# A change to a kernel

A Trainium2 kernel in Tile. Each change is traced through the code before it is run; then its result is given, and at the end why.

## The inputs

From the reference program:

~~~python
D_MODEL = 1024
BATCH = 1
SEQ = 512
DEPTH = 2
GRID_W = 64
CTX_LEN = 256
HEAD_DIM = 128
ROPE_THETA = 10000.0
EPS = 1e-6
NEG_INF = -1e30
RET_HEADS = 4
RET_DK = HEAD_DIM
RET_DV = HEAD_DIM
RET_WIDTH = RET_HEADS * RET_DV
RET_CHUNK = 128
ATT_Q_HEADS = 4
ATT_KV_HEADS = 2
ATT_GROUP = ATT_Q_HEADS // ATT_KV_HEADS
ATT_WIDTH = ATT_Q_HEADS * HEAD_DIM
ATT_KV_WIDTH = ATT_KV_HEADS * HEAD_DIM
WINDOW = 128
ATT_BLOCK = 128
EVEN_SPLITS = (RET_WIDTH, 2 * RET_WIDTH, 3 * RET_WIDTH, 4 * RET_WIDTH, 4 * RET_WIDTH + ATT_WIDTH, 4 * RET_WIDTH + ATT_WIDTH + ATT_KV_WIDTH)
EVEN_IN = 4 * RET_WIDTH + ATT_WIDTH + 2 * ATT_KV_WIDTH
EVEN_OUT = RET_WIDTH + ATT_WIDTH
HG_DK = 128
HG_HEADS = D_MODEL // HG_DK
HG_DV = D_MODEL // HG_HEADS
HG_FWIDTH = HG_HEADS * HG_DK
HG_VWIDTH = HG_HEADS * HG_DV
HG_CHUNK = 16
ODD_SPLITS = (HG_FWIDTH, 2 * HG_FWIDTH, 3 * HG_FWIDTH, 3 * HG_FWIDTH + HG_VWIDTH)
ODD_IN = 3 * HG_FWIDTH + 2 * HG_VWIDTH
MOE_GROUPS = 4
MOE_TOP_K = 2
~~~

The reference program's inputs, by name, type and shape:

~~~text
x: float32 [1, 512, 1024]
c: float32 [1, 1024]
ctx: float32 [1, 256, 1024]
c_ctx: float32 [1024]
ada_w: float32 [2, 1024, 6144]
ada_b: float32 [2, 6144]
norm_w: float32 [2, 2, 1024]
final_norm_w: float32 [1024]
ev_w_in: float32 [1, 1024, 3072]
ev_w_out: float32 [1, 1024, 1024]
ret_decay_raw: float32 [1, 2, 4]
att_sink: float32 [1, 4]
od_w_in: float32 [1, 1024, 5120]
od_w_out: float32 [1, 1024, 1024]
hg_lb_logits: float32 [2, 1024]
hg_norm_w: float32 [1, 128]
moe_wg: float32 [2, 1024, 4]
moe_bg: float32 [2, 4]
moe_we: float32 [2, 4, 1024, 8]
moe_be: float32 [2, 4, 8]
moe_w1: float32 [2, 32, 1024, 512]
moe_w3: float32 [2, 32, 1024, 512]
moe_w2: float32 [2, 32, 512, 1024]
~~~

## The kernel

This version passes the check below. Parts that the changes do not touch are left out, as marked.

~~~python
import math
from contextlib import ExitStack
import numpy as np
import concourse.bass as bass
import concourse.tile as tile
from concourse import mybir
F32 = mybir.dt.float32
F16 = mybir.dt.float16
BF = mybir.dt.bfloat16
I32 = mybir.dt.int32
AF = mybir.ActivationFunctionType
ALU = mybir.AluOpType
AX = mybir.AxisListType
PSUM = bass.MemoryType.PSUM
DRAM = bass.MemoryType.DRAM
D = 1024
NCTX = 256
NX = 512
NT = 768
SCALE = 128 ** -0.5
EPS = 1e-6
NE = 32
CAP = 96
NOV = 16
NCOL = NE + NOV
NF = 8
BIG = 1.0e6
WS = 2.0 ** 10
HS = 2.0 ** 5
YS = (2.0 ** 4, 2.0 ** 2)
UN = 1.0 / (WS * HS)
QS = 2.0 ** 4
PS = 2.0 ** 10
CONST_COLS = {}
def const_arrays():
    out = {}
    def put(group, name, a):
        a = np.asarray(a, np.float32)
        parts = out.setdefault(group, [])
        CONST_COLS[name] = (group, sum(p.shape[1] for p in parts), a.shape[1])
        parts.append(a)
    p = np.arange(128)
    rows = lambda a: np.tile(np.asarray(a)[None, :], (128, 1))
# ... lines 44 to 52 left out
    col = np.tile(np.arange(64, dtype=np.float32), 8)
# ... lines 54 to 69 left out
CONSTS = const_arrays()
class Pinned:
    def __init__(s, tc, eng):
        s.tc, s.eng = tc, eng
    def __getattr__(s, name):
        return lambda *a, **k: s.tc.keep_in_program_order(getattr(s.eng, name)(*a, **k))
class Kern:
    def __init__(s, ctx, tc, A):
        s.tc, s.nc, s.A, s.ctx = tc, tc.nc, A, ctx
        s.dbg = {k[4:]: v for k, v in A.items() if k.startswith("dbg_")}
        s.tog = 0
    def dump(s, name, view_out, tile_ap):
        if name in s.dbg:
            s.nc.gpsimd.dma_start(view_out(s.dbg[name]), tile_ap)
    def copy(s, out, in_, scale=None):
        s.tog ^= 1
        if s.tog:
            s.nc.scalar.activation(out, in_, AF.Copy, scale=1.0 if scale is None else scale)
        elif scale is None:
            s.nc.vector.tensor_copy(out, in_)
        else:
            s.nc.vector.tensor_scalar(out, in_, scale, None, op0=ALU.mult)
    def pool(s, name, bufs=1, side=None, psum=False):
        kw = dict(space=PSUM) if psum else {}
        return s.tc.tile_pool(name=name, bufs=bufs, side=side, reuse_waits="tile", **kw)
    def wtile(s, name):
        s.wn += 1
        r = s.rings[s.wn % len(s.rings)]
        return r.tile([128, 2048], F32, tag="w", name=name)
    def wload(s, views, shape, name="w", raw=None):
        t = s.wtile(name) if raw is None else raw
        if len(shape) == 1:
            v = t[:, :shape[0]]
# ... lines 103 to 111 left out
    def wsplit(s, views, shape, pool, name="ws", raw=None, v=None, late=False):
# ... lines 113 to 115 left out
        hi = pool.tile([128, 2048], F16, tag=name + "h", name=name + "h").rearrange("p (a b) -> p a b", a=a)
        lo = pool.tile([128, 2048], F16, tag=name + "l", name=name + "l").rearrange("p (a b) -> p a b", a=a)
# ... lines 118 to 124 left out
    def mm(s, ps, lhsT, rhs, first, last):
        return s.nc.tensor.matmul(ps, lhsT, rhs, start=first, stop=last)
    def pace(s, ins, after, wait=True):
        cl = mybir.DependencyClass.Sync if wait else mybir.DependencyClass.NoSync
        s.tc.add_manual_dep(ins.ins, after.ins.name, mybir.DependencyInfo(cl, mybir.DependencyReason.DATA), reason="pace")
    def mm3(s, ps, L, R, f, first, last):
        fl, fr = f
        s.mm(ps, fl(L[0]), fr(R[0]), first, False)
        s.mm(ps, fl(L[0]), fr(R[1]), False, False)
        return s.mm(ps, fl(L[1]), fr(R[0]), False, last)
    def build(s):
        nc, tc, A, ctx = s.nc, s.tc, s.A, s.ctx
        s.const = ctx.enter_context(s.pool("const"))
        s.rings = [ctx.enter_context(s.pool("ring", bufs=4, side="right"))]
        s.wn = 0
        s.dram = ctx.enter_context(tc.tile_pool(name="dram", bufs=1, space=DRAM))
        s.small = ctx.enter_context(s.pool("small", bufs=3))
        s.xres = s.dram.tile([NT, D], F32, name="xres")
        s.xmid = [s.dram.tile([NT, D], F32, name=f"xmid{i}") for i in range(2)]
        s.h2d = [s.dram.tile([NT, D], F32, name=f"h2d{i}") for i in range(2)]
        s.yd = [s.dram.tile([2 * NT, D], F32, name=f"yd{i}") for i in range(2)]
        s.modd = [[s.dram.tile([8, 512], F32, name=f"modd{l}_{g}") for g in range(3)] for l in range(2)]
# ... lines 147 to 153 left out
    def cload(s, group, pool, q):
        n = CONSTS[group].shape[1]
        t = pool.tile([128, n], F32, name="c" + group)
        q.dma_start(t, s.A[group])
        for k, (g, o, w) in CONST_COLS.items():
            if g == group:
                s.C[k] = t[:, o:o + w]
    def consts(s, ps):
# ... lines 162 to 164 left out
        s.mhalf = s.const.tile([128, 8], F32, name="mhalf")
        nc.gpsimd.memset(s.mhalf, -0.5)
        rows = s.adap.tile([128, 128], F32, name="vrows")
# ... lines 168 to 176 left out
        s.vfm = s.const.tile([128, 128], F32, name="vfm")
        t = ps.tile([128, 512], F32, tag="g", name="vps")
        nc.tensor.transpose(t[:, :128], rows, s.ident)
        nc.vector.tensor_copy(s.vfm, t[:, :128])
        s.cT = s.adap.tile([128, 8, 2, 16], F32, name="cT")
        sc = s.adap.tile([128, 16], F32, name="silc")
# ... lines 183 to 186 left out
    def ada(s, l, g, ps):
        nc, A = s.nc, s.A
        def rows(dst, src, n):
            for j in range(n):
                nc.gpsimd.dma_start(dst[32 * j:32 * j + 32], src[:, j * 512:(j + 1) * 512].to_broadcast([32, 512]))
        ab = s.adap.tile([128, 512], F32, name="adab")
        rows(ab, A["ada_b"][l:l + 1, 2048 * g:2048 * g + 2048], 4)
        if g == 2:
            nb = s.adap.tile([128, 512], F32, name="adan")
            rows(nb, A["norm_w"][l, 1:2], 2)
        pt = ps.tile([128, 512], F32, tag="a", name="adaps")
# ... lines 198 to 203 left out
        m = s.adap.tile([128, 512], F32, name="modr")
        nc.vector.tensor_tensor(m, pt, ab, op=ALU.add)
        if g == 0:
            t = ps.tile([128, 512], F32, tag="a", name="modt")
            for cb in range(4):
                nc.tensor.transpose(t[:, cb * 128:(cb + 1) * 128], m[:, cb * 128:(cb + 1) * 128], s.ident)
            fm = s.const.tile([128, 2, 2, 8], F32, name=f"modfm{l}")
            tv = t.rearrange("p (cb part j r) -> p part j cb r", cb=4, part=2, j=2)
            nw = s.small.tile([128, 8], F32, name="nwh", bufs=1)
# ... lines 213 to 220 left out
        else:
# ... lines 222 to 224 left out
            t = ps.tile([128, 512], F32, tag="a", name="modt")
# ... lines 226 to 228 left out
            s.modr[l][g] = s.const.tile([128, 2 - l, 8], F32, name=f"modr{l}{g}")
# ... lines 230 to 232 left out
    def ada_half(s, hf, ps):
        nc, A = s.nc, s.A
        ab = s.adap.tile([128, 512], F32, tag=("adab", "adan")[hf], name="adah")
# ... lines 236 to 239 left out
        pt = ps.tile([128, 512], F32, tag="a", name="adaps")
        src = A["ada_w"][0, :, :2048].rearrange("(q k p) (a b n) -> q b p k a n", k=2, p=128, a=2, b=2)
        for q in range(4):
            w = s.wtile("adaw").rearrange("p (k a n) -> p k a n", k=2, a=2)
            for k in range(2):
                nc.sync.dma_start(w[:, k], src[q, hf, :, k])
# ... lines 246 to 250 left out
        m = s.adap.tile([128, 512], F32, tag="modr", name="modh")
        nc.vector.tensor_tensor(m, pt, ab, op=ALU.add)
        t = ps.tile([128, 512], F32, tag="a", name="modt")
        for cb in range(4):
            s.ada_end = nc.tensor.transpose(t[:, cb * 128:(cb + 1) * 128], m[:, cb * 128:(cb + 1) * 128], s.ident)
        if hf == 0:
            s.modfm[0] = s.const.tile([128, 2, 2, 8], F32, name="modfm0")
            s.nwh = s.small.tile([128, 8], F32, name="nwh", bufs=1)
# ... lines 259 to 261 left out
        u = s.small.tile([128, 2, 4, 2], F32, name="adau", bufs=2)
# ... lines 263 to 269 left out
    def ada_steps(s, ps, groups):
        for l, g in groups:
            yield from s.ada(l, g, ps)
    def mod_bc(s, l, part, st, pool, tag, q=None):
        t = pool.tile([128, D], F32, tag=tag, name=tag, bufs=1)
        g, pp = divmod(part, 2)
        src = s.modd[l][g].rearrange("(j st) n -> st j n", st=2)[st:st + 1, 2 * pp:2 * pp + 2]
        (q or s.nc.gpsimd).dma_start(t.rearrange("p (j n) -> p j n", j=2), src.to_broadcast([128, 2, 512]))
        return t
    def rstd(s, xt, junk, eng=None):
        nc = s.nc
        ss = s.small.tile([128, 1], F32, name="ss", bufs=4)
        nc.scalar.activation(junk, xt, AF.Square, accum_out=ss)
        v = s.small.tile([128, 1], F32, name="vv", bufs=4)
        (eng or nc.vector).tensor_scalar(v, ss, 1.0 / D, EPS, op0=ALU.mult, op1=ALU.add)
        r = s.small.tile([128, 1], F32, name="rr", bufs=4)
        nc.gpsimd.tensor_tensor(r, v, s.mhalf[:, 0:1], op=ALU.pow)
        return r
    def transpose8(s, dst, src, ps, tag):
        for hf in range(2):
            t = ps.tile([128, 512], F32, tag=tag, name="tp")
            for c in range(4):
                k = hf * 4 + c
                s.nc.tensor.transpose(t[:, c * 128:(c + 1) * 128], src[:, k * 128:(k + 1) * 128], s.ident)
            s.copy(dst(hf), t.rearrange("p (c n) -> p c n", c=4))
    def modulate(s, l, xn, hT, ks):
        nc = s.nc
        fm = s.modfm[l]
        for st, c0, c1 in ((0, NCTX, NT), (1, 0, NCTX)):
            for k in ks:
                sc, sh = fm[:, 1, st, k:k + 1], fm[:, 0, st, k:k + 1]
                nc.scalar.activation(hT[0][:, k, c0:c1], xn[:, k, c0:c1], AF.Identity, scale=sc, bias=sh)
                nc.vector.tensor_scalar(xn[:, k, c0:c1], xn[:, k, c0:c1], sc, sh, op0=ALU.mult, op1=ALU.add)
                nc.vector.tensor_tensor(hT[1][:, k, c0:c1], xn[:, k, c0:c1], hT[0][:, k, c0:c1], op=ALU.subtract)
    def halves(s, pool, shape, name, bufs=1):
        return [pool.tile(shape, F16, tag=name + x, name=name + x, bufs=bufs) for x in "hl"]
    def split_to(s, dst, src, scale):
        s.nc.scalar.activation(dst[0], src, AF.Copy, scale=scale)
        s.nc.vector.scalar_tensor_tensor(dst[1], src, scale, dst[0], op0=ALU.mult, op1=ALU.subtract)
    def proj_fm(s, ps, w, c0, hT, t0, t1):
        p = ps.tile([128, 512], F32, tag="g", name="px")[:, :t1 - t0]
        for k in range(8):
            s.mm3(p, w, hT, (lambda a: a[:, k, c0:c0 + 128], lambda a: a[:, k, t0:t1]), k == 0, k == 7)
        return p
    def proj_tm(s, ps, hT, t, ws, n):
        p = ps.tile([128, 512], F32, tag="g", name="pv")[:, :n]
        m = 8 // len(ws)
        for k in range(8):
            s.mm3(p, hT, ws[k // m], (lambda a: a[:, k, t * 128:(t + 1) * 128], lambda a: a[:, k % m]), k == 0, k == 7)
        return p
    def even(s):
        nc, tc, A = s.nc, s.tc, s.A
        with ExitStack() as es:
            pa = es.enter_context(s.pool("ev"))
            mid, es2 = ExitStack(), ExitStack()
            psp = es.enter_context(s.pool("evps", psum=True))
            class PS:
                def tile(_, shape, dt, tag, name):
                    return psp.tile(shape, dt, tag=tag, name=name, bufs={"g": 2, "s": 3, "t": 1, "o": 1, "a": 1}[tag])
# ... lines 329 to 332 left out
            proj = ExitStack()
            pwo = es2.enter_context(s.pool("evwo", side="right"))
            hT = s.halves(proj.enter_context(s.pool("evH", side="right")), [128, 8, NT], "hT")
            pw = mid.enter_context(s.pool("evwt", bufs=2))
            stage = ExitStack()
            st_ = stage.enter_context(s.pool("evstage", bufs=2))
            xnT = st_.tile([128, 8, NT], F32, name="xnT", bufs=1)
# ... lines 340 to 344 left out
            def x_tile(i, t):
                xt = st_.tile([128, D], F32, name="xt", bufs=5)
                nc.sync.dma_start(xt, s.src_rows(0, t))
                r = s.rstd(xt, junk[:, i * D:(i + 1) * D])
                nc.vector.tensor_scalar(xt, xt, r, None, op0=ALU.mult)
                s.transpose8(lambda hf: xnT[:, hf * 4:hf * 4 + 4, t * 128:(t + 1) * 128], xt, ps, "s")
# ... lines 351 to 366 left out
            sink = s.const.tile([128, 2, 4], F32, name="sink")
            nc.sync.dma_start(sink[:, 0], A["att_sink"].to_broadcast([128, 4]))
            lg = s.const.tile([128, 8], F32, name="lg")
# ... lines 370 to 373 left out
            def rope(dst, px):
                rot = wk.tile([128, 512], F32, name="rot")
                for q in range(4):
                    o = q ^ 1
                    nc.scalar.activation(rot[32 * q:32 * q + 32], px[32 * o:32 * o + 32], AF.Copy)
                nc.vector.tensor_tensor(rot, rot, s.C["ropes"], op=ALU.mult)
                t1 = wk.tile([128, 512], F32, name="t1")
                nc.vector.tensor_tensor(t1, px, s.C["ropec"], op=ALU.mult)
                nc.vector.tensor_tensor(t1, t1, rot, op=ALU.add)
                s.split_to(dst, t1, 1.0)
            def roped(w, c0, dst):
                rope([x[:, NCTX:] for x in dst], s.proj_fm(ps, w, c0, hT, NCTX, NT))
                s.split_to([x[:, :NCTX] for x in dst], s.proj_fm(ps, w, c0, hT, 0, NCTX), UN * QS)
# ... lines 387 to 404 left out
            lgx = s.const.tile([128, 3, 4], F32, name="lgx")
# ... lines 406 to 408 left out
            dl = ph.tile([128, 896], F32, name="dl")
# ... lines 410 to 416 left out
            for h in range(4):
# ... lines 418 to 428 left out
                gt = wk.tile([128, 1280], F32, tag="gt", name="gt")
# ... lines 430 to 434 left out
                if h == 3:
                    proj.close()
                    pool = es2.enter_context(s.pool("evwo2", side="right"))
                    wo[0][0] = s.wsplit(None, [4, 512], pool, "wo00", v=s.wo_load(wov, 0, 0))
                    raws = [s.wo_load(wov, a, 1) for a in range(2)]
                    def last():
                        wo[1] = [s.wsplit(None, [4, 512], pool, f"wo{a}1", v=raws[a], late=True) for a in range(2)]
# ... lines 442 to 446 left out
    def attend(s, g, b, aq, ak, av, y, sink, wk, ps):
# ... lines 448 to 450 left out
        mx = s.small.tile([128, 2, 2], F32, name="amx")
        sb = wk.tile([128, 2, 640], F32, tag="A", name="asb")
        pc = ps.tile([128, 512], F32, tag="s", name="spc")
        for hh in range(2):
            qb = lambda a: a[:, hh, b * 128:(b + 1) * 128]
            s.mm3(pc[:, hh * 256:hh * 256 + 256], aq, ak, (qb, lambda a: a[:, g, :NCTX]), True, True)
            if nl:
                sp = ps.tile([128, 512], F32, tag="s", name="sp")
# ... lines 459 to 466 left out
        ng = s.small.tile([128, 2], F32, name="ang")
        sc = SCALE / QS ** 2
        nc.vector.scalar_tensor_tensor(ng, mx[:, :, 1], -sc, sink[:, 1, 2 * g:2 * g + 2], op0=ALU.mult, op1=ALU.min)
        es = s.small.tile([128, 2], F32, name="aes")
        nc.vector.tensor_tensor(es, ng, sink[:, 0, 2 * g:2 * g + 2], op=ALU.add)
        nc.scalar.activation(es, es, AF.Exp)
        sm = s.small.tile([128, 2, 2], F32, name="asm")
        n = nl * 128 + 256
# ... lines 475 to 480 left out
        den = s.small.tile([128, 2], F32, name="aden")
        nc.vector.tensor_tensor(den, sm[:, :, 1], es, op=ALU.add)
        if nl:
            nc.vector.tensor_tensor(den, den, sm[:, :, 0], op=ALU.add)
# ... lines 485 to 488 left out
        pt = wk.tile([128, 2, 5, 256], F16, tag="gt", name="apt")
        pt = [pt[:, 0], pt[:, 1]]
        for i0 in range(0, len(kbs), 2):
            m_ = min(2, len(kbs) - i0)
            tp = ps.tile([128, 512], F32, tag="t", name="atp")
# ... lines 494 to 498 left out
        o = ps.tile([128, 512], F32, tag="o", name="ao")
# ... lines 500 to 503 left out
    def retain(s, h, qk, v, gt, y, lg, lgx, dl, wk, ps, step, last):
        nc = s.nc
        strips = wk.tile([128, 1536], F32, tag="A", name="strips")
# ... lines 507 to 513 left out
        e1 = wk.tile([128, 2, 128], F32, name="e1", bufs=1)
# ... lines 515 to 522 left out
        for ctx_, q0, n, tiles, tag in ((0, NCTX, NX, (0, 1, 2, 3, 4, 5), "o"), (1, 0, NCTX, (0, 1), "t")):
            o = ps.tile([128, 512], F32, tag=tag, name="ro")[:, :n]
            for i, J in enumerate(tiles):
                sp = ps.tile([128, 512], F32, tag="s", name="rs")[:, :n]
# ... lines 527 to 532 left out
                a = wk.tile([128, 512], F32, name="t1")[:, :n]
                nc.vector.scalar_tensor_tensor(a, sp, SCALE / QS, d, op0=ALU.mult, op1=ALU.mult)
                a2 = [x[:, :n] for x in s.halves(wk, [128, 512], "ra", bufs=3)]
                s.split_to(a2, a, 1.0)
                s.mm3(o, v, a2, (lambda x: x[:, J, h * 128:(h + 1) * 128], lambda x: x), i == 0, i == len(tiles) - 1)
                if i % 2:
                    step()
            sq = wk.tile([128, 512], F32, name="t1")[:, :n]
            nc.scalar.activation(sq, o, AF.Square, scale=QS ** -2)
            ms = ps.tile([128, 512], F32, tag="s", name="rms")[:, :n]
# ... lines 543 to 547 left out
        for _, _, _, sq in parts:
            nc.scalar.activation(sq, sq, AF.Ln)
        for q0, n, o, sq in parts:
            nc.scalar.activation(sq, sq, AF.Exp, scale=-0.5)
            t = wk.tile([128, 512], F32, name="rot")[:, :n]
# ... lines 553 to 555 left out
    def src_rows(s, l, t):
        A = s.A
        if l == 0:
            return A["ctx"][0, t * 128:(t + 1) * 128] if t < 2 else A["x"][0, (t - 2) * 128:(t - 1) * 128]
        return s.xres[t * 128:(t + 1) * 128]
    def wo_load(s, w_out, a, b):
        wv = w_out.rearrange("(k p) n -> p k n", p=128)
        return s.wload(wv[:, a * 4:a * 4 + 4, b * 512:(b + 1) * 512], [4, 512])
    def route_prep(s, l, streams, ps, tag):
        nc, V = s.nc, s.nc.vector
        t = s.wtile("wgt")
        wge, q = [t[:, 288 * i:288 * i + 288].rearrange("p (k n) -> p k n", k=8) for i in range(2)]
        bge, red = t[:, 576:612], t[:, 612:648]
# ... lines 569 to 571 left out
        for st in streams:
            V.tensor_tensor(q, wge, s.modr[l][1][:, st][:, :, None].to_broadcast([128, 8, 36]), op=ALU.mult)
            V.tensor_reduce(red, q.rearrange("p k n -> p n k"), axis=AX.X, op=ALU.add)
            lb = ps.tile([128, 512], F32, tag=tag, name="lb")[:, :36]
            s.mm(lb, s.C["ones"], red, True, True)
            s.bgm[st] = s.const.tile([128, 36], F32, tag="bgm", name="bgm", bufs=2)
            V.scalar_tensor_tensor(s.bgm[st], lb, 128.0, bge, op0=ALU.mult, op1=ALU.add)
    def mix_out(s, l, y, yc0, wo, tiles, ks, ps, tags):
        nc, tc, A = s.nc, s.tc, s.A
        T = len(tiles)
        un = 1.0 / (WS * YS[l])
        with ExitStack() as es:
            R = s.route_state(l, T)
            with ExitStack() as es2:
# ... lines 586 to 588 left out
                wge = bp.tile([128, 8, 36], F32, name="wge")
# ... lines 590 to 592 left out
                for j, (n, b) in enumerate(order):
                    t = tiles[n]
                    i, c0, st = t - (6 - T), t * 128 - yc0, int(t < 2)
                    if b == 0:
                        if n == 0 or st != int(tiles[n - 1] < 2):
                            m2, m4, m3 = [s.mod_bc(l, part, st, bp, f"m{part}") for part in (2, 4, 3)]
                        xrs[n] = wk.tile([128, D], F32, name="oxr")
# ... lines 600 to 603 left out
                    p = ps.tile([128, 512], F32, tag=tags["po"][j % 3], name="po")
# ... lines 605 to 614 left out
                    xT = wk.tile([128, 8, 128], F32, name="oxT", bufs=1)
                    for hf in range(2):
                        tp = ps.tile([128, 512], F32, tag=tags["tp"], name="tp")
# ... lines 618 to 621 left out
                    lp = ps.tile([128, 512], F32, tag=tags["lp"], name="lp")
                    for k in range(8):
                        s.mm(lp[:, :36], xT[:, k], wge[:, k], k == 0, k == 7)
                    r = s.rstd(xr, wk.tile([128, D], BF, tag="r12", name="ojk", bufs=1))
                    h2 = wk.tile([128, D], F32, name="oh2", bufs=1)
                    nc.vector.scalar_tensor_tensor(h2, xr, r, m4, op0=ALU.mult, op1=ALU.mult)
                    hp = wk.tile([128, D], F32, name="ohp", bufs=1)
# ... lines 629 to 633 left out
    def route_state(s, l, T):
        nc = s.nc
        c = lambda shape, nm, dt=F32: s.const.tile(shape, dt, tag=nm, name=f"{nm}{l}")
        R = dict(l=l, T=T, oh=c([128, T, 2, 32], "roh"), pos=c([128, T, 2], "rpos"), gate=c([128, T, 2], "rgate"),
                 cb=c([128, 2 * T + 1, 32], "rcb", BF), tab=[])
        nc.gpsimd.memset(R["cb"][:, T], 0.0)
        if l == 0:
            s.tri = s.const.tile([128, 2, 128], BF, name="tri")
            nc.gpsimd.tensor_tensor(s.tri[:, 0], s.C["ltri"], s.ident, op=ALU.subtract)
            nc.gpsimd.memset(s.tri[:, 1], 1.0)
        s.R = R
        return R
    def route_tile(s, R, m, i, lp, r, bgm, wk, ps):
        nc, V, C = s.nc, s.nc.vector, s.C
        T = R["T"]
        oh, pos, gate, cb = R["oh"][:, i], R["pos"][:, i], R["gate"][:, i], R["cb"]
        n = [0]
        def tl(shape, dt=F32, bufs=2):
            n[0] += 1
            return wk.tile(shape, dt, name=f"r{n[0]}", bufs=bufs)
        L = tl([128, 36])
        V.scalar_tensor_tensor(L, lp[:, :36], r, bgm, op0=ALU.mult, op1=ALU.add)
        G, E = L[:, 0:4], L[:, 4:36]
# ... lines 657 to 676 left out
        pp = ps.tile([128, 512], F32, tag=R["tags"]["lp"], name="pp")[:, :32]
# ... lines 678 to 698 left out
        if m == 0:
            R["ps"] = [ps.tile([128, 512], F32, tag=t, name="tab" + t)[:, :96] for t in R["tags"]["tab"]]
# ... lines 701 to 705 left out
    def table(s, R, tp, g, n, wk, name):
# ... lines 707 to 709 left out
        z = wk.tile([128, 2, n], F32, tag="r8" if name == "m" else "tz" + name, name="tz" + name, bufs=2 if name == "m" else 1)
        V.tensor_scalar(z, tv[:, 0:2], 0.0, BIG, op0=ALU.is_equal, op1=ALU.mult)
        u = wk.tile([128, 2, n], F32, tag="r8" if name == "m" else "tu" + name, name="tu" + name, bufs=2 if name == "m" else 1)
        V.tensor_scalar(u, tv[:, 0:2], mul, s.C[half], op0=ALU.mult, op1=ALU.add)
        ix = s.const.tile([128, 2, n], I32, name=f"ix{name}{g}{R['l']}")
        V.tensor_tensor(ix, u, z, op=ALU.add)
        gt = s.const.tile([128, n], F32, name=f"gt{name}{g}{R['l']}")
        nc.scalar.activation(gt, tv[:, 2], AF.Copy)
        return ix, gt
    def tables(s, R, ps, wk):
        R["tab"] = [s.table(R, R["ps"][g], g, 32, wk, "m") for g in range(2)]
        T = R["T"]
        pp = ps.tile([128, 512], F32, tag=R["tags"]["lp"], name="cnt")[:, :32]
        s.mm(pp, s.tri[:, 1], R["cb"][:, 2 * T], True, True)
        R["tot"] = s.const.tile([128, 32], F32, tag="tot", name=f"tot{R['l']}")
        s.nc.vector.tensor_copy(R["tot"], pp)
        R["fl"] = s.const.tile([128, 32], I32, tag="fl", name=f"fl{R['l']}")
        s.nc.vector.tensor_scalar(R["fl"], R["tot"], 64.0, None, op0=ALU.is_gt)
    def overflow(s, R, mp, bank):
        nc, C = s.nc, s.C
        V = Pinned(s.tc, s.nc.vector)
        T, l = R["T"], R["l"]
        J = 2 * T
        n = [0]
        def tl(shape, dt=F32):
            n[0] += 1
            return mp.tile(shape, dt, name=f"o{n[0]}")
        def tt(o, a, b, op):
            V.tensor_tensor(o, a, b, op=op)
# ... lines 739 to 745 left out
        slot = tl([128, J])
# ... lines 747 to 761 left out
        oi = s.const.tile([128, NOV + 1], I32, name=f"oi{l}")
# ... lines 763 to 778 left out
            tt(rhs[:, :, i], o16, tv[:, :, i:i + 1].to_broadcast([128, J, NOV]), ALU.mult)
        gf = R["gate"].rearrange("p t k -> p (t k)")
        tt(rhs[:, :, 2], o16, gf[:, :, None].to_broadcast([128, J, NOV]), ALU.mult)
        R["otab"] = []
        for g, nm in enumerate(("p64", "p32")):
            sl = mp.tile([128, J, 128], F32, name="osl")
            tt(sl, C[nm][:, None, :].to_broadcast([128, J, 128]), slot[:, :, None].to_broadcast([128, J, 128]), ALU.is_equal)
            tp = bank[:, 128 + 128 * g:128 + 128 * g + 3 * NOV]
            for j in range(J):
                i = s.mm(tp, sl[:, j], rhs[:, j].rearrange("p a b -> p (a b)"), j == 0, j == J - 1)
                if j == 0:
                    s.tc.keep_in_program_order(i)
            R["otab"].append(s.table(R, tp, g, NOV, mp, f"o{g}"))
        R["oi"] = oi
    def moe(s, l):
        nc, tc, A = s.nc, s.tc, s.A
        ntok = (6, 4)[l] * 128
        w1 = A["moe_w1"][l].rearrange("e (p k) n -> e p k n", p=128)
        w3 = A["moe_w3"][l].rearrange("e (p k) n -> e p k n", p=128)
        w2 = A["moe_w2"][l].rearrange("e (k p) n -> e p k n", p=128)
        hv = [s.h2d[l][:ntok].rearrange("t (h n) -> (t h) n", h=m) for m in (2, 4)]
        yv = [s.yd[l][:2 * ntok].rearrange("t (h n) -> (t h) n", h=m) for m in (2, 4)]
        with ExitStack() as es:
            rb = es.enter_context(s.pool(f"ringb{l}", bufs=(2, 3)[l], side="right"))
            ra = es.enter_context(s.pool(f"ringa{l}", bufs=(4, 3)[l], side="right"))
            rc = es.enter_context(s.pool(f"ringc{l}", side="right"))
            ring = [ra] * (4, 3)[l] + [rb] * (2, 3)[l] + [rc]
            mp = es.enter_context(s.pool(f"moe{l}"))
            wk = es.enter_context(s.pool(f"moew{l}", bufs=2))
            pst = es.enter_context(s.pool(f"moet{l}", bufs=2, psum=True))
            psa = es.enter_context(s.pool(f"moea{l}", bufs=3, psum=True))
            pso = es.enter_context(s.pool(f"moeo{l}", psum=True))
            psy = es.enter_context(s.pool(f"moey{l}", bufs=2, psum=True))
            NG = 4
            hg = []
            for i in range(NG):
                a = mp.tile([128, 512], F32, name=f"hga{i}")
                b = mp.tile([128, 256], F32, name=f"hgb{i}")
                nc.gpsimd.memset(a, 0.0)
                nc.gpsimd.memset(b, 0.0)
                hg.append((a, b))
            scat, turn, chain, gathers = [], [0], [], []
            ahead = [-1, -1, -2, -2] + [[0, 0, 1, 1, 2, 2, 3, 3, 5, 5, 5, 5], [0, 0, 0, 1, 1, 1, 3, 3, 3, 3, 3, 3]][l]
            def columns(e):
                return [(ix[:, 0, e:e + 1], ix[:, 1, e:e + 1], gt[:, e:e + 1]) for ix, gt in s.R["tab"]]
            def gather(e, cols):
                for g, m in ((0, 2), (1, 4)):
                    i = nc.gpsimd.indirect_dma_start(
                        out=hg[e % NG][g], out_offset=None, in_=hv[g],
                        in_offset=bass.IndirectOffsetOnAxis(ap=cols[g][0], axis=0),
                        bounds_check=ntok * m - 1, oob_is_err=False)
                    if e in (0, 1):
                        tc.keep_in_program_order(i)
                    gathers.append(i)
            def scatter(yt, cols, g):
                m = (2, 4)[g]
                i = nc.gpsimd.indirect_dma_start(
                    out=yv[g], out_offset=bass.IndirectOffsetOnAxis(ap=cols[g][1], axis=0),
                    in_=yt, in_offset=None, bounds_check=2 * ntok * m - 1, oob_is_err=False)
                for j in (scat if len(scat) < 2 * NE else scat[:2 * NE - 2] + scat[2 * NE:]):
                    tc.declare_no_dep(i.ins, j.ins, reason="other rows")
                scat.append(i)
            def at(wv, e, k0, k1):
                if isinstance(e, int):
                    return wv[e, :, k0:k1]
                return wv[bass.ds(e, 1), :, k0:k1].rearrange("a p k n -> (a p) k n")
            def wdma(e, dst, src):
                x = nc.sync.dma_start(dst, src)
                if isinstance(e, int):
                    if chain:
                        s.pace(x, chain[-1], False)
                    if len(chain) < len(ahead):
                        if ahead[len(chain)] >= 0:
                            s.pace(x, s.marks[ahead[len(chain)]])
                        elif ahead[len(chain)] == -2:
                            s.pace(x, s.oxr1, True)
                    elif len(chain) < len(ahead) + 2:
                        s.pace(x, gathers[3])
                    chain.append(x)
            def load13(e):
                r = []
                for a in range(2):
                    t = ring[turn[0] % 7].tile([128, 2, 4, 512], F32, name="mw")
                    turn[0] += 1
                    for i, wv in enumerate((w1, w3)):
                        wdma(e, t[:, i], at(wv, e, 4 * a, 4 * a + 4))
                    r.append(t)
                return r
            def load2(e):
                r = [s.wtile("mw").rearrange("p (a b) -> p a b", a=2) for _ in range(2)]
                for a in range(2):
                    wdma(e, r[a], at(w2, e, 2 * a, 2 * a + 2))
                return r
            def xpose(e, g):
                n = (4, 2)[g]
                x = wk.tile([128, n, 128], F32, name="xa" if g == 0 else "xb")
                t = pst.tile([128, 512], F32, tag="t", name="xt")
                for c in range(n):
                    i = nc.tensor.transpose(t[:, c * 128:(c + 1) * 128], hg[e % NG][g][:, c * 128:(c + 1) * 128], s.ident)
                    if e < 2:
                        tc.keep_in_program_order(i)
                v = t[:, :n * 128].rearrange("p (c n) -> p c n", c=n)
                if g == 0:
                    nc.scalar.activation(x, v, AF.Copy)
                else:
                    nc.vector.tensor_copy(x, v)
                return x
            zero = mp.tile([128, 256], BF, name="zero")
            nc.gpsimd.memset(zero, 0.0)
            def when(e, work, out):
                with tc.If(flag[e] > 0) as c:
                    work()
                with c.Else():
                    s.mm(out[:, :256], zero[:, :128], zero, True, True)
            def up_a(w, x):
                pa = psa.tile([128, 512], F32, tag="a", name="pa")
                for k in range(8):
                    wt = w[k // 4][:, :, k % 4]
                    for h in range(2):
                        s.mm(pa[64 * h:64 * h + 64], x[:, k % 4, 64 * (k // 4):64 * (k // 4) + 64],
                             wt[:, :, h * 256:h * 256 + 256], k == 0, k == 7)
                return pa
            def up_b(pb, w, x):
                for k in range(8):
                    wt = w[k // 4][:, :, k % 4]
                    for q in range(4):
                        s.mm(pb[32 * q:32 * q + 32, :256], x[:, k % 2, 32 * (k // 2):32 * (k // 2) + 32],
                             wt[:, :, q * 128:q * 128 + 128], k == 0, k == 7)
            def gate(g, p, c0, n):
                nc.scalar.activation(g[:, c0:c0 + n], p[:, :n], AF.Silu)
                nc.vector.tensor_tensor(g[:, c0:c0 + n], g[:, c0:c0 + n], p[:, n:2 * n], op=ALU.mult)
            def gxpose(g):
                t = pst.tile([128, 512], F32, tag="t", name="gt")
                for c in range(3):
                    nc.tensor.transpose(t[:, c * 128:(c + 1) * 128], g[:, c * 128:(c + 1) * 128], s.ident)
                gT = wk.tile([128, 384], F32, name="gT")
                nc.vector.tensor_copy(gT, t[:, :384])
                return gT
            def down_a(w, gT, cols):
                ya = psy.tile([128, 512], F32, tag="y", name="ya")
# ... lines 919 to 923 left out
                sa = wk.tile([128, 512], F32, name="sa")
# ... lines 925 to 929 left out
            def down_b(yb, w, gT):
                for f in range(4):
                    wt = w[f // 2][:, f % 2]
                    for q in range(4):
                        s.mm(yb[32 * q:32 * q + 32, :256], gT[:, 256 + 32 * f:288 + 32 * f], wt[:, q * 256:q * 256 + 256], f == 0, f == 3)
            def tail_b(yb, cols):
                sb = wk.tile([128, 256], F32, name="sb")
                if l == 0:
                    nc.vector.tensor_scalar(sb, yb[:, :256], cols[1][2], None, op0=ALU.mult)
                else:
                    nc.vector.scalar_tensor_tensor(sb, yb[:, :256], cols[1][2], m5b, op0=ALU.mult, op1=ALU.mult)
                scatter(sb, cols, 1)
            pbt = lambda: psa.tile([128, 512], F32, tag="a", name="pb")
            ybt = lambda: psy.tile([128, 512], F32, tag="y", name="yb")
            flag = {}
            def load_flags(e):
                ins, v = nc.values_load_multi_w_load_instructions(
                    s.R["fl"][0:1, e:e + NF], engines=[mybir.EngineType.PE], min_val=0, max_val=1,
                    skip_runtime_bounds_check_because="the result of a comparison")
                if e:
                    for i in ins:
                        tc.keep_in_program_order(i)
                flag.update({e + i: x for i, x in enumerate(v)})
            gather(0, columns(0))
            gather(1, columns(1))
            if l == 1:
                m5a, m5b = mp.tile([128, 512], F32, name="m5a"), mp.tile([128, 256], F32, name="m5b")
                for t, m in ((m5a, 2), (m5b, 4)):
                    n = D // m
                    for i in range(m):
                        src = s.modd[1][2][4 + 2 * (i * n // 512):5 + 2 * (i * n // 512), i * n % 512:i * n % 512 + n]
                        s.pace(nc.gpsimd.dma_start(t[128 // m * i:128 // m * (i + 1)], src.to_broadcast([128 // m, n])), gathers[3], False)
            w2t = [load2(0), load2(1)]
            w13 = [load13(0), load13(1), load13(2)]
            xs = {0: [xpose(0, 0), xpose(0, 1)]}
            g, pb, yb, gT = {}, {}, {}, {}
            for e in range(NE + 1):
# ... lines 967 to 978 left out
                    pa = up_a(w13[e], xs[e][0])
                if e:
                    gT[e - 1] = gxpose(g[e - 1])
                if e + 1 < NE:
                    xs[e + 1] = [xpose(e + 1, 0), xpose(e + 1, 1)]
                if e < NE:
                    g[e] = wk.tile([128, 384], F32, name="gg")
                    gate(g[e], pa, 0, 256)
                if e > 1:
                    tail_b(yb[e - 2], columns(e - 2))
                if e:
                    down_a(w2t[e - 1], gT[e - 1], columns(e - 1))
                if e < NE:
                    pb[e] = pbt()
                    when(e, lambda: up_b(pb[e], w13[e], xs[e][1]), pb[e])
                if e:
                    yb[e - 1] = ybt()
                    when(e - 1, lambda: down_b(yb[e - 1], w2t[e - 1], gT[e - 1]), yb[e - 1])
                if e == 20:
                    s.overflow(s.R, mp, pso.tile([128, 512], F32, name="ov"))
                if e == 27:
                    nov = nc.values_load(s.R["oi"][0:1, NOV:NOV + 1], min_val=0, max_val=NOV)
            tail_b(yb[NE - 1], columns(NE - 1))
            if l == 1:
                big = lambda pool: pool.tile([128, 2, 4, 512], F32, name="mw").rearrange("p a b c -> p (a b c)")
                fin = s.final_load(big(rb), big(rb))
            else:
                s.vraw = s.vload(0)
            with tc.For_i(0, nov, 1) as o:
                cols = []
                for ix, gt in s.R["otab"]:
                    c = wk.tile([128, 2], I32, name="ocol")
                    nc.vector.tensor_copy(c[:, 0:1], ix[:, 0, bass.ds(o, 1)])
                    nc.vector.tensor_copy(c[:, 1:2], ix[:, 1, bass.ds(o, 1)])
                    g = wk.tile([128, 1], F32, name="ogate")
                    nc.vector.tensor_copy(g, gt[:, bass.ds(o, 1)])
                    cols.append((c[:, 0:1], c[:, 1:2], g))
                e = nc.values_load(s.R["oi"][0:1, bass.ds(o, 1)], engines=[mybir.EngineType.SP], min_val=0, max_val=NE - 1)
                gather(NE, cols)
                w, wd = load13(e), load2(e)
                pa = up_a(w, xpose(NE, 0))
                xb, p = xpose(NE, 1), pbt()
                up_b(p, w, xb)
                gg = wk.tile([128, 384], F32, name="gg")
                gate(gg, pa, 0, 256)
                gate(gg, p, 256, 128)
                t = gxpose(gg)
                down_a(wd, t, cols)
                p = ybt()
                down_b(p, wd, t)
                tail_b(p, cols)
            if l == 1:
                s.final(fin, big(ra), big(ra), big(rb))
    def combine_load(s, l, t, wk, ntok):
        nc = s.nc
        r = [wk.tile([128, D], F32, name=n, bufs=b) for n, b in (("cxm", 3), ("cy0", 3), ("cy1", 3))]
        x = t if l == 0 else t + 2
        nc.sync.dma_start(r[1], s.yd[l][t * 128:(t + 1) * 128])
        nc.sync.dma_start(r[2], s.yd[l][ntok + t * 128:ntok + (t + 1) * 128])
        nc.sync.dma_start(r[0], s.xmid[l][x * 128:(x + 1) * 128])
        return r
    def combine(s, tiles, m5=None, eng=None, pin=False):
        nc = s.nc
        xm, y0, y1 = tiles
        i = (eng or nc.gpsimd).tensor_tensor(y0, y0, y1, op=ALU.add)
        if pin:
            s.tc.keep_in_program_order(i)
        if m5 is not None:
            i = nc.vector.tensor_tensor(y0, y0, m5, op=ALU.mult)
            if pin:
                s.tc.keep_in_program_order(i)
        nc.vector.tensor_tensor(y0, y0, xm, op=ALU.add)
        return y0
    def vload(s, b):
        win = s.A["od_w_in"][0].rearrange("(k p) n -> p k n", p=128)
        return [s.wload(win[:, 4 * a:4 * a + 4, 3072 + 512 * b:3584 + 512 * b], [4, 512]) for a in range(2)]
    def odd(s):
        nc, tc, A = s.nc, s.tc, s.A
        V = nc.vector
        with ExitStack() as es:
            pa = es.enter_context(s.pool("od"))
            mid, es2, proj = ExitStack(), ExitStack(), ExitStack()
            psp = es.enter_context(s.pool("odps", psum=True))
            class PS:
                def tile(_, shape, dt, tag, name):
                    return psp.tile(shape, dt, tag=tag, name=name, bufs={"g": 3, "s": 2, "t": 2, "o": 1}[tag])
            ps = PS()
            y = s.halves(pa, [128, 8, NX], "oyT")
            pw = es2.enter_context(s.pool("odwt", bufs=4, side="right"))
            hT = s.halves(proj.enter_context(s.pool("odH", side="right")), [128, 8, NT], "hT")
            win = A["od_w_in"][0].rearrange("(k p) n -> p k n", p=128)
            ph = mid.enter_context(s.pool("odh"))
            v = ph.tile([128, 6, D], F32, name="ov")
            fm = s.modfm[1]
            with s.pool("odstage", bufs=2) as st_:
# ... lines 1074 to 1082 left out
                for t in range(6):
# ... lines 1084 to 1089 left out
                    xn = st_.tile([128, D], F32, name="xn")
                    r = s.rstd(xt, xn)
                    nc.scalar.activation(xn, xt, AF.Copy, scale=r)
                    for hf in range(2):
                        tp = ps.tile([128, 512], F32, tag="t", name="tp")
# ... lines 1095 to 1097 left out
                        h32 = st_.tile([128, 4, 128], F32, name="h32")
# ... lines 1099 to 1107 left out
            lb = ph.tile([128, 7, 8], F32, name="lb")
# ... lines 1109 to 1119 left out
            rst = ph.tile([128, 6, 128], F32, name="rst")
# ... lines 1121 to 1123 left out
            for h in range(8):
                def wpair(c0, c1):
                    return s.wsplit([win[:, :, c + h * 128:c + h * 128 + 128] for c in (c0, c1)], [8, 256], pw)
# ... lines 1127 to 1133 left out
                sg = wk.tile([128, 2, NT], F32, name="sig", bufs=2)
# ... lines 1135 to 1137 left out
                gs = wk.tile([128, NX], F32, name="gs", bufs=2)
# ... lines 1139 to 1141 left out
                q = wk.tile([128, NX], F32, name="q", bufs=2)
                V.tensor_scalar(q, s.proj_fm(ps, wq, 0, hT, NCTX, NT), UN, None, op0=ALU.mult)
                if h == 7:
                    proj.close()
                    pool = es2.enter_context(s.pool("odwo", side="right"))
                    raws = [s.wo_load(wov, a, 1) for a in range(2)]
                    def last():
                        wo[1] = [s.wsplit(None, [4, 512], pool, f"wo{a}1", v=raws[a], late=True) for a in range(2)]
# ... lines 1150 to 1153 left out
    def hgrn(s, h, q, sg, gs, v, y, lb, wk, ps, last):
        nc = s.nc
        V = nc.vector
        R2 = range(2)
        lf = wk.tile([128, 2, NT], F32, tag="lk", name="lf")
# ... lines 1159 to 1161 left out
        a = wk.tile([128, 2, NT], F32, name="a")
# ... lines 1163 to 1165 left out
        kp = wk.tile([128, 2, NT], F32, tag="lk", name="kp")
        ge = wk.tile([128, 2, 6], F32, name="ge", bufs=2)
# ... lines 1168 to 1177 left out
        qp = wk.tile([128, 2, NX], F32, name="qp")
        nc.scalar.activation(qp, al, AF.Exp)
        V.tensor_tensor(qp, qp, q2, op=ALU.mult)
        eq = wk.tile([128, 2, 1024], F32, name="eq")
        ek = wk.tile([128, 2, 1024], F32, name="ek")
        def sides(d, n):
            hn = n // 2
            return (slice(hn, n), slice(0, hn), hn - 1) if d == 0 else (slice(0, hn), slice(hn, n), hn)
# ... lines 1186 to 1210 left out
        sps = [ps.tile([128, 512], F32, tag="s", name="hs") for d in R2]
# ... lines 1212 to 1227 left out
        for d in R2:
            sp = sps[d]
            am = wk.tile([128, 4, 128], F32, tag="am", name="am", bufs=2)
# ... lines 1231 to 1233 left out
            kt = wk.tile([128, 5, 128], F32, name="kt", bufs=1)
            for i0, m in ((0, 4), (4, 1)):
                tp = ps.tile([128, 512], F32, tag="t", name="ktp")
# ... lines 1237 to 1240 left out
            S = wk.tile([128, 5, 128], F32, name="S", bufs=2)
            for i in range(5):
                t = order[i]
                u = ps.tile([128, 512], F32, tag="t", name="u")[:, :128]
# ... lines 1245 to 1253 left out
        o = ps.tile([128, 512], F32, tag="o", name="ho")
# ... lines 1255 to 1259 left out
        sq = wk.tile([128, 512], F32, tag="am", name="hsq", bufs=2)
        nc.scalar.activation(sq, o, AF.Square)
        ms = ps.tile([128, 512], F32, tag="s", name="hms")
# ... lines 1263 to 1268 left out
        s.split_to([x[:, h] for x in y], gs, 0.5 * UN * YS[1])
    def final_load(s, a, b):
        q = s.nc.sync
        xm = a.rearrange("p (t d) -> p t d", t=4)
        for t in range(4):
            q.dma_start(xm[:, t], s.xmid[1][(t + 2) * 128:(t + 3) * 128])
        fw = b[:, D:2 * D]
        q.dma_start(fw, s.A["final_norm_w"].rearrange("(a d) -> a d", a=1).to_broadcast([128, D]))
        return xm, fw
    def final(s, fin, a, b, c):
        nc = s.nc
        xm, fw = fin
        y0, y1, o = [x.rearrange("p (t d) -> p t d", t=4) for x in (a, b, c)]
        yv = s.yd[1][:2 * NX].rearrange("(k t p) d -> k p t d", k=2, p=128)
        for k, y in ((0, y0), (1, y1)):
            for t in range(4):
                nc.sync.dma_start(y[:, t], yv[k, :, t])
        for t in range(4):
            (nc.gpsimd if t % 2 else nc.vector).tensor_tensor(y0[:, t], y0[:, t], xm[:, t], op=ALU.add)
        rs = []
        for t in range(4):
            nc.vector.tensor_tensor(y0[:, t], y0[:, t], y1[:, t], op=ALU.add)
            rs.append(s.rstd(y0[:, t], o[:, t], nc.gpsimd))
        for t in range(4):
            nc.vector.scalar_tensor_tensor(o[:, t], y0[:, t], rs[t], fw, op0=ALU.mult, op1=ALU.mult)
            nc.sync.dma_start(s.A["out"][0, t * 128:(t + 1) * 128], o[:, t])
def body(tc, A):
    with ExitStack() as ctx:
        Kern(ctx, tc, A).build()
_INS = ['x', 'c', 'ctx', 'c_ctx', 'ada_w', 'ada_b', 'norm_w', 'final_norm_w', 'ev_w_in', 'ev_w_out', 'ret_decay_raw',
        'att_sink', 'od_w_in', 'od_w_out', 'hg_lb_logits', 'hg_norm_w',
        'moe_w1', 'moe_w3', 'moe_w2']
def layouts(inputs):
    we = np.asarray(inputs["moe_we"]).transpose(0, 2, 1, 3).reshape(2, D, 32)
    wge = np.concatenate([np.asarray(inputs["moe_wg"]), we], 2).reshape(2, 8, 128, 36).transpose(0, 2, 1, 3)
    bge = np.concatenate([np.asarray(inputs["moe_bg"]), np.asarray(inputs["moe_be"]).reshape(2, 32)], 1)
    return {**CONSTS, "wge": np.ascontiguousarray(wge), "bge": np.ascontiguousarray(bge)}
def kernel(**inputs):
# ... lines 1307 to 1313 left out
    for k, a in arrays.items():
        A[k[3:]] = nc.dram_tensor(k, a.shape, mybir.dt.from_np(a.dtype), kind="ExternalInput").ap()
    A["out"] = nc.dram_tensor("out0", (1, NX, D), F32, kind="ExternalOutput").ap()
# ... lines 1317 to 1321 left out
~~~

## The check

Each version is built for the chip and then run in the instruction-level simulator with its race detector on. The run must end, and the outputs must be finite and agree with the reference within bounds. A version can fail by a data race, a semaphore race, a deadlock, NaN or inf, wrong values, a read of memory that it has not written, or a refusal by the build. The simulator fills memory that was never written with NaN and refuses most reads of bytes that still belong to an earlier tile. Tile gives a tile its slot at its first write; tiles of one tag take their slots in the order in which the code first writes them, while other ready work may be reordered; a deadlock over slots is found when the kernel is built.

## Change 1, to the kernel above

~~~diff
--- before.py
+++ after.py
@@ -801,8 +801,8 @@
         with ExitStack() as es:
             rb = es.enter_context(s.pool(f"ringb{l}", bufs=(2, 3)[l], side="right"))
             ra = es.enter_context(s.pool(f"ringa{l}", bufs=(4, 3)[l], side="right"))
-            rc = es.enter_context(s.pool(f"ringc{l}", side="right"))
-            ring = [ra] * (4, 3)[l] + [rb] * (2, 3)[l] + [rc]
+            rc = es.enter_context(s.pool(f"ringc{l}", bufs=2, side="right"))
+            ring = [ra] * (4, 3)[l] + [rb] * (2, 3)[l]
             mp = es.enter_context(s.pool(f"moe{l}"))
             wk = es.enter_context(s.pool(f"moew{l}", bufs=2))
             pst = es.enter_context(s.pool(f"moet{l}", bufs=2, psum=True))
@@ -817,7 +817,7 @@
                 nc.gpsimd.memset(a, 0.0)
                 nc.gpsimd.memset(b, 0.0)
                 hg.append((a, b))
-            scat, turn, chain, gathers = [], [0], [], []
+            scat, turn, chain, gathers = [], [0, 0], [], []
             ahead = [-1, -1, -2, -2] + [[0, 0, 1, 1, 2, 2, 3, 3, 5, 5, 5, 5], [0, 0, 0, 1, 1, 1, 3, 3, 3, 3, 3, 3]][l]
             def columns(e):
                 return [(ix[:, 0, e:e + 1], ix[:, 1, e:e + 1], gt[:, e:e + 1]) for ix, gt in s.R["tab"]]
@@ -858,14 +858,16 @@
             def load13(e):
                 r = []
                 for a in range(2):
-                    t = ring[turn[0] % 7].tile([128, 2, 4, 512], F32, name="mw")
+                    t = ring[turn[0] % 6].tile([128, 2, 4, 512], F32, name="mw")
                     turn[0] += 1
                     for i, wv in enumerate((w1, w3)):
                         wdma(e, t[:, i], at(wv, e, 4 * a, 4 * a + 4))
                     r.append(t)
                 return r
             def load2(e):
-                r = [s.wtile("mw").rearrange("p (a b) -> p a b", a=2) for _ in range(2)]
+                r = [(rc if turn[1] % 3 == 2 else s.rings[0]).tile([128, 2048], F32, tag="w", name="mw").rearrange("p (a b) -> p a b", a=2)
+                     for _ in range(2)]
+                turn[1] += 1
                 for a in range(2):
                     wdma(e, r[a], at(w2, e, 2 * a, 2 * a + 2))
                 return r
@@ -1001,7 +1003,7 @@
             tail_b(yb[NE - 1], columns(NE - 1))
             if l == 1:
                 big = lambda pool: pool.tile([128, 2, 4, 512], F32, name="mw").rearrange("p a b c -> p (a b c)")
-                fin = s.final_load(big(rb), big(rb))
+                fin = s.final_load(big(ra), big(ra))
             else:
                 s.vraw = s.vload(0)
             with tc.For_i(0, nov, 1) as o:
@@ -1028,7 +1030,7 @@
                 down_b(p, wd, t)
                 tail_b(p, cols)
             if l == 1:
-                s.final(fin, big(ra), big(ra), big(rb))
+                s.final(fin, big(rb), big(rb), big(ra))
     def combine_load(s, l, t, wk, ntok):
         nc = s.nc
         r = [wk.tile([128, D], F32, name=n, bufs=b) for n, b in (("cxm", 3), ("cy0", 3), ("cy1", 3))]
~~~

### Trace

1. The diff, hunk by hunk.
   - Hunk 1: pool `ringc{l}` goes from `bufs=1` to `bufs=2`; `ring` loses `[rc]` and has 6 entries: l=0 `[ra]*4+[rb]*2`, l=1 `[ra]*3+[rb]*3`.
   - Hunk 2: `turn` becomes `[0, 0]`; the second entry counts `load2` calls.
   - Hunk 3: `load13` indexes `turn[0] % 6`; `load2` takes both its tiles from `rc` when `turn[1] % 3 == 2`, else from `s.rings[0]`, tag "w", shape `[128, 2048]` F32.
   - Hunk 4: for l=1 `final_load` gets two `ra` tiles where it had two `rb` tiles.
   - Hunk 5: `final` gets `rb`, `rb`, `ra` where it had `ra`, `ra`, `rb`.

2. Space. The old `rc` tile was `[128, 2, 4, 512]` F32, 4096*4 = 16384 bytes per partition, one buffer. The new `rc` tile is `[128, 2048]` F32, 8192 bytes, two buffers, so 16384 bytes. `rc` holds only tag "w" now, since `ring` no longer includes it and no other line names `rc`. `ra` and `rb` keep their `bufs` and their tile shape. The total does not change, and the pool order on the right side does not change either. Closed by `bufs=2` times 8 KiB.

3. The `load13` rotation, l=0. Before, there were 7 slots: ra x4, rb x2, rc x1. Now there are 6. Expert e takes turns 2e and 2e+1. Expert 0: ra, ra. Expert 1: ra, ra. Expert 2: rb, rb. Expert 3: turns 6 and 7, index 0 and 1, ra with its first two slots again. Each pool's own rotation therefore agrees with the ring index: `ra` with four buffers is taken four times per six turns, and `rb` twice. For l=1: expert 0 is ra, ra; expert 1 is ra, rb; expert 2 is rb, rb; expert 3 is ra, ra. Three tiles per pool per six turns, three buffers each. A slot is reused exactly six tiles later, that is by expert e+3.

4. Does the loop load expert e+3 before expert e is consumed? The opening is `w13 = [load13(0), load13(1), load13(2)]`, six tiles, which is all six slots. The loop head, lines 967 to 978, is left out, and it must issue the later loads, since `w13[e]` and `w2t[e - 1]` are indexed to 31. With seven slots the passing kernel could hold three experts and half of the fourth. If the left-out line issues `load13(e + 3)` at the top of trip e, its first tile needs expert 0's first slot, which `up_a(w13[0], ...)` and `up_b(pb[0], w13[0], ...)` read later in code.

5. Would that be a deadlock? The DMA goes out on `nc.sync`; the slot frees when its last readers on TensorE finish. Those readers wait for expert 0's weights and the gathered rows, not for expert 3's weights. In the old kernel, expert 3's second tile (turn 7, index 0) already had to wait for expert 0's first tile in the same way, and expert 3's first tile took rc. Now both wait. The waiting DMA holds back later instructions on the SP queue; what might sit behind it that expert 0 or 1 needs? `w2t = [load2(0), load2(1)]` is issued first, then experts 0 to 2, so experts 0 and 1 have everything ahead in the queue. The next question is w2 of expert 2.

6. `load2` by hand. Call 0: `turn[1]`=0, ring; call 1: ring; call 2: `2 % 3 == 2`, rc; calls 3 and 4: ring; call 5: rc. The list comprehension reads `turn[1]` before it is incremented, so both tiles of one call go to one pool. Calls 0 and 1 fill the four buffers of `s.rings[0]`; call 2 fills the two of `rc`; call 3 reuses call 0's slots; call 4 call 1's; call 5 call 2's. So w2 depth grows from two experts to three. Call e needs expert e-3's `down_a` and `down_b` to be done, where it used to need expert e-2's.

7. Ordering on the SP queue. `wdma` has `if chain: s.pace(x, chain[-1], False)`, a NoSync edge, so weight DMAs issue in code order. Suppose `load13(e+3)` and `load2(e+2)` are both issued in trip e, in either order. `load13(e+3)` waits for expert e's `up_a`/`up_b`; these need w13[e], loaded earlier in the chain. `load2(e+2)` waits for `down` of expert e-1, which runs in trip e from `down_a(w2t[e - 1], ...)` and needs w2t[e-1], loaded earlier. Neither needs anything behind it. TensorE order within trip e is `up_a(e)`, `gxpose(e-1)`, the two `xpose(e+1)`, `down_a(e-1)`, `up_b(e)`, `down_b(e-1)`, and no item uses weights later than e. No cycle arises from the printed consumers.

8. Do the `ahead` marks make a cycle? `len(ahead)` is 16; chain items 0 to 15 are four w2 DMAs (two calls, two each) and twelve w13 DMAs (three experts, two tiles, two each). 4+12 = 16, unchanged. The next two items get `s.pace(x, gathers[3])`; `gathers` has four entries after `gather(0)` and `gather(1)`. The `ahead` targets come from earlier phases; `gathers[3]` comes from this phase's own `gather(1)`, which needs no expert weights. But the early w13 DMAs are paced to marks of `mix_out`, and their memory is the same: turns 0 to 5 previously took ra x4, rb x2 for l=0, and take the same now. For l=1 ra x3, rb x3, the same. So the first sixteen DMAs land in exactly the same places as before. The seventeenth and onwards are where rc appeared (turn 6).

9. First write to `rc`. Formerly turn 6, an expert-3 w13 DMA; now call 2 of `load2`. Both follow the first sixteen in the chain. Could rc's address overlap an earlier phase's pool that is not released? The pool covers the same 16 KiB; `reuse_waits="tile"` makes the new tile wait on the earlier tiles in those bytes. Two 8 KiB tiles wait where one 16 KiB tile waited, and the earlier phase's tiles do not depend on expert weights. This closes.

10. The `s.rings` tiles and other users: `s.wtile` increments `s.wn`, and `s.rings` has one entry, so `s.wn % len(s.rings)` is always 0. Skipping that increment changes nothing. Name "mw" and tag "w" match what `wtile` passed. After the loop `s.vload(0)` for l=0 takes two ring tiles that persist in `s.vraw`, outside the overflow loop.

11. The overflow loop. Static calls of `load2`: 32, indices 0 to 31. The call in `For_i` is index 32: `32 % 3 == 2`, so rc. Before, it took two ring tiles, beside the two of `s.vraw`; the ring has four. Now it takes rc, leaving the ring alone. Its `load13` is turns 64 and 65: `64 % 6 == 4`, `65 % 6 == 5`, both rb for either l. The body is traced once, so each needs its slots once.

12. Conflict for l=1: `fin` is taken before the loop and read by `s.final` after it, so its tiles live through the loop. Now `big(ra), big(ra)` takes two of ra's three; the loop takes two rb, three available. After the loop `s.final(fin, big(rb), big(rb), big(ra))`: ra has fin's two plus one = 3; rb needs two of three with the loop's tiles ended. With the old 7-cycle, turn 64 % 7 = 1 and 65 % 7 = 2, both ra, so fin was in rb; the swap is what the new indices require. No slot deadlock.

13. `final` arguments: `a, b, c` become y0, y1 and o, each `[128, 4096]` viewed as `(t d)` with t=4; `fw = b[:, D:2 * D]` fits. Sizes are alike in ra and rb. Every y0, y1 column is loaded before the adds, and o is written by `rstd`'s junk output and by the final product. `fin`'s ra writes wait for experts 30 and 31 to leave: static turns 60 to 63 index 0 to 3; expert 30 is ra, ra and expert 31 is ra, rb. ra's three slots all hold last-expert tiles, whose readers lie before `fin` in code.

14. Weighing. The riskiest access is the `For_i` load of w13 into `rb` while `fin` lives in a ring pool; it closes by `64 % 6 = 4` and `fin` in `ra`. The remaining uncertainty is lines 967 to 978, where the load distance is not seen; a load whose queue position blocks an earlier need would turn the six-slot ring into a deadlock. The printed code gives no such cycle. A pass is the forecast.

Verdict before the run: it passes the check (chance of passing: 83 in 100).

### Result

The version passed the check. It also gave the right result on a Trainium2 chip.

## Why change 1 passed

A near version deadlocked:

~~~text
DeadlockException: Deadlock detected!
Tile mw_17380 (needed by I-17342, BassTileLoopBlock from kernel.py::1009) is waiting for a slot of tag 'mw' (without tag= or offset=, a tile's tag is its name) of pool 'ringb1' (bufs=3); only 2 of that tag's slots are held (by mw_17335, mw_17336), but this control-flow block can't start until as many are free as its body uses.
If the tiles on a line above must be live at the same time, raise bufs= for their tag or give some of them another tag.
  line 1319, in kernel: with tile.TileContext(nc) as tc:
~~~

From that version to this one:

~~~diff
--- before.py
+++ after.py
@@ -1004,5 +1004,5 @@
             if l == 1:
                 big = lambda pool: pool.tile([128, 2, 4, 512], F32, name="mw").rearrange("p a b c -> p (a b c)")
-                fin = s.final_load(big(rb), big(rb))
+                fin = s.final_load(big(ra), big(ra))
             else:
                 s.vraw = s.vload(0)
@@ -1031,5 +1031,5 @@
                 tail_b(p, cols)
             if l == 1:
-                s.final(fin, big(ra), big(ra), big(rb))
+                s.final(fin, big(rb), big(rb), big(ra))
     def combine_load(s, l, t, wk, ntok):
         nc = s.nc
~~~

The easiest place to break was layer 1, where `fin` is loaded before `tc.For_i(0, nov, 1)` and read after it by `s.final`, so its two tiles hold their slots throughout the loop. The loop body calls `load13` once. The 32 experts used turns 0 to 63, so the body takes turns 64 and 65, and 64 % 6 = 4 and 65 % 6 = 5. With `[ra] * 3 + [rb] * 3` both are `rb`, which has `bufs=3`.

The line that keeps it right is `fin = s.final_load(big(ra), big(ra))`: `rb` keeps all three slots for a body that needs two. The near version wrote `big(rb), big(rb)`. Its message says that `ringb1` has two of three slots held, by `mw_17335` and `mw_17336`, and that the block cannot start until as many are free as its body uses. One free slot is less than two. That rule comes from the message; that the two held tiles are the `big(rb)` pair is likely, since it does not say so.

After the loop `s.final(fin, big(rb), big(rb), big(ra))` needs two of `rb`'s three, while `ra` holds two for `fin` and gives the third.

In the original kernel 64 % 7 = 1 and 65 % 7 = 2 chose `ra`, so `fin` in `rb` was safe there.

The trace in hindsight. Step 12 decided it: it placed the loop's two tiles in `rb` and the live `fin` tiles in `ra`, and counted both pools after the loop. The near version's message confirms that count. No step that the forecast rested on proves false. Step 13 names one expert too many: `fin` takes two of `ra`'s slots, and turns 60 and 61, both of expert 30, hold the two that come free first, so it need not wait for expert 31.

Steps 4 and 7 rested on left-out lines 967 to 978 for the load distance, and step 8 took the origin of the marks from lines not printed. The pass shows that the load distance, which stays unprinted, causes no deadlock in this version. It also settles the doubt of step 9 about space from earlier phases.

To carry over. When a change alters the modulus or pool order of a weight ring, recompute which pool the loop body lands in and check that tiles live across the loop leave that pool as many free slots as the body uses.
